# A change to a kernel

A Trainium2 kernel in Tile. Each change is traced through the code before it is run; then its result is given, and at the end why.

## The inputs

From the reference program:

~~~python
D_MODEL = 1024
BATCH = 1
SEQ = 256
DEPTH = 1
HEAD_DIM = 64
SB_HEADS = 8
MB_HEADS = 8
SB_WIDTH = SB_HEADS * HEAD_DIM
MB_WIDTH = MB_HEADS * HEAD_DIM
SB_QBLOCK = 128
MB_BLOCK = 256
MB_TOPK = 3
MB_QCHUNK = 64
REL_BUCKETS = 32
REL_MAX_DIST = 128
IN_WIDTH = 3 * SB_WIDTH + 3 * MB_WIDTH + 2 * D_MODEL
N_EXPERTS = 64
N_GROUPS = 8
TOPK_GROUPS = 4
TOPK_EXPERTS = 8
EXPERT_FF = 256
SHARED_FF = 256
ROUTED_SCALE = 2.5
MOE_ROW_BLOCK = 256
N_MOD = 6
EPS = 1e-6
NEG = -1e30
D_CONV = D_MODEL
CONV_WIDTH = 3
MLA_HEADS = 8
QK_NOPE = 128
QK_ROPE = 64
V_HEAD = 128
Q_LORA = 256
KV_LORA = 128
ROPE_THETA = 10000.0
Q_BLOCK = 128
MEM_LEN = 256
MEM_HEADS = 4
MEM_HEAD_DIM = D_MODEL // MEM_HEADS
N_EXPERTS_2 = 16
EXPERT_FF_2 = 1024
CAPACITY_FACTOR = 2
IN_COLS = 3 * D_CONV + Q_LORA + KV_LORA + QK_ROPE + 2 * D_MODEL
_drawn_inputs = setup_inputs
def setup_inputs(seed=0):
    out = dict(first_inputs(seed))
    for name, value in second_inputs(seed + 1).items():
        if name != "x":
            out[name + "_2"] = value
    return out
def setup_inputs(seed=0):
    import zlib
    import numpy as np
    out = dict(_drawn_inputs(seed))
    spreads = {}
    factors = {'norm_mix_g_2': 2.917,
     'conv_b_2': 4.249,
     'q_norm_g_2': 8.0,
     'kv_norm_g_2': 8.0,
     'b_gate_2': 8.0,
     'norm_mem_g_2': 8.0,
     'norm_memkv_g_2': 8.0,
     'norm_moe_g_2': 10.209,
     'norm_final_g_2': 8.031}
    for name, (base, spread) in spreads.items():
        noise = np.random.default_rng([zlib.crc32(name.encode()), seed]).standard_normal(out[name].shape)
        drawn = base * np.exp(spread * noise) if base else spread * noise
        out[name] = __import__('jax').numpy.asarray(drawn.astype(out[name].dtype))
    for name, factor in factors.items():
        out[name] = (out[name] * factor).astype(out[name].dtype)
    return out
~~~

## The kernel

This version passes the check below. Parts that the changes do not touch are left out, as marked.

~~~python
import math
from collections import deque
from contextlib import ExitStack, nullcontext
import numpy as np
import concourse.bass as bass
import concourse.tile as tile
from concourse import mybir
from concourse.masks import make_identity
F32 = mybir.dt.float32
F32R = mybir.dt.float32r
BF16 = mybir.dt.bfloat16
I32 = mybir.dt.int32
# ... lines 13 to 17 left out
P = 128
T = 256
D = 1024
KD = D // P
# ... lines 22 to 27 left out
def _group_pairs():
# ... lines 29 to 32 left out
    while s or p or q:
        for lst in ((p, p), (q, s if s else p) if q else (p, p)):
            g = [l.pop(0) for l in lst if l]
            if g:
                out.append(g)
# ... lines 38 to 41 left out
    if TAP is not None and name in TAP:
        nc.sync.dma_start(TAP[name], ap)
def body(tc, I, out):
    nc = tc.nc
    ctx = ExitStack()
    const = ctx.enter_context(tc.tile_pool(name="const", bufs=1))
# ... lines 48 to 52 left out
    def bank(tag="d"):
        return banks["pool"].tile([P, 512], F32, name="ps_" + tag, tag=tag, bufs=banks["bufs"][tag])
    def big(slot, shape, dt, name):
        return const.tile(shape, dt, name=name, tag=f"m{slot}")
# ... lines 57 to 59 left out
        def take():
            n[0] += 1
            return t[:, (n[0] - 1) % 4]
        return take
    lanes = deque()
    def ring_tile():
        w = big(lanes[0], [P, 2048], F32, "w")
        lanes.rotate(-1)
        return w
    def add_lanes(*ids):
        lanes.extend(ids)
    def drop_lanes(*ids):
        for i in ids:
            lanes.remove(i)
    def load(src):
        w = ring_tile()
        w = w[:, :src.shape[-1]]
        nc.sync.dma_start(w, src)
        return w
    def cload(name, shape, dt=F32, eng=None):
        t = const.tile(shape, dt, name="c_" + name)
        (eng or nc.scalar).dma_start(t, I[name])
        return t
    vec = cload("vec", list(I["vec"].shape), eng=nc.sync)
    xT = big(0, [P, KD, T], F32, "xT")
    def col(name, n):
        o = VEC[name]
        return vec[:, o:o + n]
    ident = const.tile([P, P], F32, name="ident")
    make_identity(nc, ident)
    ones = const.tile([P, P], F32, name="ones")
    nc.vector.memset(ones, 1.0)
    epsc = const.tile([P, 1], F32, name="epsc")
    nc.vector.memset(epsc, EPS)
    ident2 = const.tile([P, 64], F32, name="ident2")
    nc.vector.tensor_add(ident2, ident[:, :64], ident[:, 64:])
    ident32 = const.tile([P, 32], F32, name="ident32")
    nc.vector.tensor_add(ident32, ident2[:, :32], ident2[:, 32:])
    iota = col("iota", P)
    iotac = col("iotac", 1)
    slotc = lambda n: col("iotac" if n == 1 else f"slot{n}", 1)
    own = lambda n: col(f"own{n}", 2 * n)
# ... lines 102 to 107 stand in the diff
    mod = const.tile([P, 6, KD], F32, name="mod")
    def squares(pool, acc, src, ks, scale=None, eng=None):
        for k in ks:
            sq = acc if k == 0 else pool.tile([P, T], F32, name="sq", tag="t1", bufs=5)
            last = nc.scalar.activation(sq, src[:, k], AF.Square, scale=1.0 if scale is None else scale[:, k:k + 1])
            if k:
                (eng or nc.gpsimd).tensor_add(acc, acc, sq)
        return last
    def token_sums(acc):
        ps = bank("t")
        for b in range(2):
            nc.tensor.matmul(ps[:, b:b + 1], acc[:, b * P:(b + 1) * P], ones[:, :1], start=True, stop=True)
        return ps[:, :2]
    def rsqrt_of(pool, ms, width, after=None):
        n = ms.shape[-1]
        new = lambda name: pool.tile([P, n], F32, name=name, tag="t1" if n == T else "rs", bufs=5 if n == T else 8)
        m = new("ms")
        nc.vector.tensor_scalar(m, ms, 1.0 / width, EPS, op0=ALU.mult, op1=ALU.add)
        y = new("rs0")
        if after is not None:
            ld = nc.scalar.preload_act_table_set("natural_log_exp_and_others")
            order(ld, after)
        ln = nc.scalar.activation(y, m, AF.Ln)
        if after is not None:
            order(ln, ld)
        nc.scalar.activation(y, y, AF.Exp, scale=-0.5)
        t = new("rs1")
        nc.vector.tensor_mul(t, y, y)
        nc.vector.scalar_tensor_tensor(t, t, -0.5, m, op0=ALU.mult, op1=ALU.mult)
        r = pool.tile([P, n], F32, name="rstd", tag="rrow" if n == T else "rs", bufs=2 if n == T else 8)
        nc.vector.scalar_tensor_tensor(r, t, 1.5, y, op0=ALU.add, op1=ALU.mult)
        return r
    def rows(dst, r, tag="t"):
        ps = bank(tag)
        for b in range(2):
            nc.tensor.matmul(ps[:, b * P:(b + 1) * P], r[:, b:b + 1].to_broadcast([P, P]), ident, start=True, stop=True)
        nc.vector.tensor_copy(dst, ps[:, :T])
        return dst
    def order(late, early):
        tc.add_manual_dep(late.ins, early.ins.name,
                          mybir.DependencyInfo(mybir.DependencyClass.NoSync, mybir.DependencyReason.DATA),
                          reason="order")
# ... lines 150 to 164 left out
    def passes(k, region, hv, lv, ah, al, start, stop, tok=False):
        for u, (w, a) in enumerate(((hv, ah), (hv, al), (lv, ah))):
# ... lines 167 to 186 left out
    class Split:
        def __init__(self, *slots):
            self.slots = deque(slots)
        def chunk(self, w, nk, ncols, eng=nc.vector):
            hs, ls = [], []
            n2 = max(nk // 2, 1)
            for u in range(nk // n2):
# ... lines 194 to 197 left out
                hs.append(hi.rearrange("p (k n) -> p k n", k=n2))
                ls.append(lo.rearrange("p (k n) -> p k n", k=n2))
            return (lambda k, a, b: hs[k // n2][:, k % n2, a:b]), (lambda k, a, b: ls[k // n2][:, k % n2, a:b])
        def feat(self, src, ah, al, ncols, nk, evac, loaded=None, eng=nc.vector):
            hv, lv = self.chunk(load(src) if loaded is None else loaded, nk, ncols, eng)
# ... lines 203 to 210 left out
        def tok(self, src, ah, al, ncols, nk, evac, loaded=None, eng=nc.vector):
            hv, lv = self.chunk(load(src) if loaded is None else loaded, nk, ncols, eng)
# ... lines 213 to 225 left out
    add_lanes(17, 18, 19, 20, 5, 6, 10, 12, 13)
    sc = pa.tile([P, KD], F32, name="sc")
    nc.scalar.activation(sc, col("c", KD), AF.Silu)
# ... lines 229 to 231 left out
    def ada(ps, u, first, last, pair):
        for half in range(2):
            w = load(I["w_ada"][2 * pair + half]).rearrange("p (k n) -> p k n", k=4)
            for j in range(4):
                mm = nc.tensor.matmul(ps[32 * j:32 * j + 32], scz[:, 4 * half + j, 31 - u:63 - u], w[:, j],
                                 start=(first and half == 0), stop=(last and half == 1),
                                 tile_position=(0, 32 * j))
        return mm
# ... lines 240 to 251 left out
    wk = [load(I["w_mem_kv"][0])]
    nc.sync.dma_start(xT, I["xT"])
    def memk(i):
        SP.feat(None, hm_hi, hm_lo, 256, KD,
                lambda j, ps: nc.vector.tensor_mul(mem_k[:, 2 * i:2 * i + 2], ps,
                                                   rm[:, None, :].to_broadcast([P, 2, T])), loaded=wk[i])
    gm = col("norm_memkv_g", KD)
    for k in range(KD):
        nc.scalar.activation(hm_hi[:, k], hm[:, k], AF.Copy, scale=gm[:, k:k + 1])
        nc.vector.scalar_tensor_tensor(hm_lo[:, k], hm[:, k], gm[:, k:k + 1], hm_hi.bitcast(F32)[:, k],
                                       op0=ALU.mult, op1=ALU.subtract)
    acc = pa.tile([P, T], F32, name="acc", tag="acc", bufs=2)
    last = squares(pa, acc, hm, range(KD), eng=nc.vector)
    rmc = const.tile([P, 2], F32, name="rmc")
    nc.vector.tensor_copy(rmc, rsqrt_of(pa, token_sums(acc), D, last))
    rm = rows(pa.tile([P, T], F32, name="rm"), rmc)
    for k in range(KD):
        nc.gpsimd.tensor_scalar(hm[:, k], hm[:, k], gm[:, k:k + 1], 0.0, op0=ALU.mult, op1=ALU.add)
    flip = pa.tile([P, P], F32, name="flip", tag="flip")
    nc.gpsimd.memset(flip, 1.0)
    nc.gpsimd.affine_select(out=flip, in_=flip, pattern=[[1, P]], base=1 - P, channel_multiplier=1,
                            compare_op=ALU.is_equal, fill=0.0)
# ... lines 274 to 290 left out
    for i in range(4):
        mm = ada(ps_a, i, i == 0, i == 3, i)
        if i < 3:
            wk.append(load(I["w_mem_kv"][i + 1]))
# ... lines 295 to 299 left out
    bias = big(11, [P, 8, 256], F32, "bias")
    for i in range(4):
        ps = bank("t")
        f = nc.tensor.matmul(ps, flip, relU[:, 2 * i:2 * i + 2].rearrange("p a n -> p (a n)"), start=True, stop=True)
        order(f, mm)
        nc.vector.tensor_copy(bias[:, 2 * i:2 * i + 2].rearrange("p a n -> p (a n)"), ps)
    A1 = pa.tile([P, KD], F32, name="A1")
    nc.vector.scalar_tensor_tensor(A1, mod[:, 1], 1.0, col("norm1_g", KD), op0=ALU.add, op1=ALU.mult)
    h_hi = big(8, [P, KD, T], F32R, "h_hi")
    h_lo = big(9, [P, KD, T], F32R, "h_lo")
    for k in range(KD):
        nc.scalar.activation(xr[:, k], xr[:, k], AF.Identity, scale=A1[:, k:k + 1], bias=mod[:, 0, k:k + 1])
        split(xr[:, k], h_hi[:, k], h_lo[:, k])
    drop_lanes(5, 6, 10, 12, 13)
    wr = const.tile([P, KD, 64], F32, name="wr")
    nc.gpsimd.dma_start(wr, I["w_router"])
    rbias = const.tile([P, 64], F32, name="rbias")
    nc.gpsimd.dma_start(rbias, I["router_bias"].to_broadcast([P, 64]))
    caprow = const.tile([1, 64], F32, name="caprow")
    nc.gpsimd.dma_start(caprow, I["caprow"])
    qk = {}
    for nm, slot in (("sb", 3), ("mb", 4)):
        t = big(slot, [P, 8, T], F32, "qk_" + nm)
        qk["q_" + nm], qk["k_" + nm] = t[:, :4], t[:, 4:]
    v_all = big(10, [P, 4, 512], F32, "v")
    v_sb, v_mb = v_all[:, :2], v_all[:, 2:]
    def qk_chunk(nm, c, base):
        def evac(j, ps):
            nc.scalar.activation(qk[nm][:, 2 * c:2 * c + 2], ps, AF.Copy, scale=0.125 if nm[0] == "q" else 1.0)
        SP.feat(I["w_in"][base + c], h_hi, h_lo, 256, KD, evac)
    def v_chunk(v, c, base):
        def evac(j, ps):
            nc.scalar.copy(v[:, :, 256 * c:256 * c + 256], ps)
        SP.tok(I["w_in"][base + c], h_hi, h_lo, 256, KD, evac)
# ... lines 334 to 343 left out
    def more_ada():
        u = next(pairs, None)
        if u is not None:
            ada(ps_a2, u, u == 0, u == 7, 4 + u)
    def qkv(nm, v, base):
        for c in range(2):
            qk_chunk("q_" + nm, c, base)
        more_ada()
        for c in range(2):
            qk_chunk("k_" + nm, c, base + 2)
        more_ada()
        for c in range(2):
            v_chunk(v, c, base + 4)
# ... lines 357 to 359 left out
    nc.gpsimd.affine_select(out=ntri, in_=ntri, pattern=[[-1, P]], base=0, channel_multiplier=1,
                            compare_op=ALU.is_ge, fill=0.0)
# ... lines 362 to 369 left out
    def scores(lhs, rhs, n, i0, l0, nl, r0, nr, stop=True):
        pss = [bank("s").rearrange("p (h q) -> p h q", q=nr) for _ in range(2)]
        for i in range(n):
            for r in range(2):
                q = slice(64 * r, 64 * r + 64)
                nc.tensor.matmul(pss[r][:, i], lhs[q, i0 + i, l0:l0 + nl], rhs[q, i0 + i, r0:r0 + nr],
                                 start=(i == 0), stop=(stop and i == n - 1))
        return pss
    def softplus(ps, nq, name):
# ... lines 379 to 382 left out
        nc.scalar.activation(t, t, AF.Ln, bias=1.0)
        sp = (keep() if nq == P else spl()).rearrange("p (h q) -> p h q", q=nq)
        nc.vector.scalar_tensor_tensor(sp.rearrange("p h q -> p (h q)"), f, 0.0, t, op0=ALU.max, op1=ALU.add)
        nc.gpsimd.affine_select(out=sp, in_=sp, pattern=[[0, 512 // nq], [1, nq]], base=0, channel_multiplier=-1,
                                compare_op=ALU.is_gt, fill=0.0)
        return sp
    def stick(ps, nq):
        a = (keep() if nq == P else aTs()).rearrange("p (h q) -> p h q", q=nq)
        nc.scalar.activation(a, ps, AF.Exp)
        nc.gpsimd.affine_select(out=a, in_=a, pattern=[[0, 512 // nq], [1, nq]], base=0, channel_multiplier=-1,
                                compare_op=ALU.is_gt, fill=0.0)
        return a
    def av(nm, v, j, a0, a1):
        ps = bank("t").rearrange("p (a t) -> p a t", a=2)
# ... lines 397 to 405 left out
        split(ps, oc[nm][0][:, 2 * j:2 * j + 2], oc[nm][1][:, 2 * j:2 * j + 2])
# ... lines 407 to 423 left out
    def mb_p(n, i0, qb):
        nk = P * (qb + 1)
        pss = scores(qk["q_mb"], qk["k_mb"], n, i0, qb * P, P, 0, nk)
        ps_ = []
        for r in range(2):
            s = pa.tile([P, n, nk], F32, name="mb_s", tag="t512", bufs=3)
            nc.vector.tensor_add(s, pss[r], bias[:, 2 * i0 + r:2 * (i0 + n - 1) + r + 1:2, T - nk:])
            m = pa.tile([P, n], F32, name="mb_m", tag="mbm", bufs=4)
            nc.vector.reduce_max(m, s, axis=AX)
            nc.vector.tensor_scalar(m, m, -1.0, 0.0, op0=ALU.mult, op1=ALU.add)
            l = pa.tile([P, n], F32, name="mb_l", tag="mbl", bufs=4)
            for i in range(n):
                nc.scalar.activation(s[:, i], s[:, i], AF.Exp, bias=m[:, i:i + 1], accum_out=l[:, i:i + 1])
            nc.vector.reciprocal(l, l)
            p = (keep() if nk == P else spl()).rearrange("p (h q) -> p h q", h=n)
            for i in range(n):
                nc.gpsimd.tensor_scalar(p[:, i], s[:, i], l[:, i:i + 1], 0.0, op0=ALU.mult, op1=ALU.add)
            ps_.append(p)
# ... lines 442 to 444 left out
    for j in range(2):
        p1 = mb_p(2, 2 * j, 1)
        a0 = []
        for r in range(2):
            ps = bank("t").rearrange("p (h q) -> p h q", h=2)
            for i in range(2):
                nc.tensor.transpose(ps[:, i, :P], p0[r][:, 2 * j + i], ident)
                nc.tensor.transpose(ps[:, i, P:], p1[r][:, i, :P], ident)
            a = aTs().rearrange("p (h q) -> p h q", h=2)
            nc.vector.tensor_copy(a, ps)
            a0.append(a)
        ps = bank("t").rearrange("p (h q) -> p h q", h=4)
        for r in range(2):
            for i in range(2):
                nc.tensor.transpose(ps[:, 2 * r + i], p1[r][:, i, P:], ident)
# ... lines 460 to 462 left out
    add_lanes(10, 12, 13)
# ... lines 464 to 470 left out
    A2 = const.tile([P, KD], F32, name="A2")
    nc.vector.scalar_tensor_tensor(A2, mod[:, 4], 1.0, col("norm2_g", KD), op0=ALU.add, op1=ALU.mult)
    B2 = mod[:, 3]
    ps = bank("t")
    for k in range(KD):
        nc.tensor.matmul(ps[:, :64], B2[:, k:k + 1].to_broadcast([P, P]), wr[:, k], start=(k == 0),
                         stop=(k == KD - 1))
    b0 = const.tile([P, 64], F32, name="b0")
    nc.vector.tensor_copy(b0, ps[:, :64])
    wra = wr
    nc.vector.tensor_mul(wra, wr, A2[:, :, None].to_broadcast([P, KD, 64]))
# ... lines 482 to 488 left out
    for c in range(2):
        gts = []
        for u in range(2):
            gts.append(gmb().rearrange("p (a t) -> p a t", a=2))
# ... lines 493 to 500 left out
    for q in range(2):
        ps = bank("t")
        for k in range(4):
            nc.tensor.matmul(ps[:, k * P:(k + 1) * P], B2[:, 4 * q + k:4 * q + k + 1].to_broadcast([P, P]), ident,
                             start=True, stop=True)
        nc.vector.tensor_copy(b2row[:, q * 512:(q + 1) * 512], ps)
    hx = big(7, [P, KD, T + 1], F32, "hx")
    nc.vector.tensor_copy(hx[:, :, T], B2)
    h2 = hx[:, :, :T]
    acc = pa.tile([P, T], F32, name="acc", tag="acc", bufs=2)
    ps_lg = bank("s")
    for c in range(4):
        def ev_x(j, ps):
            for a in range(2):
                k = 2 * c + a
                nc.vector.scalar_tensor_tensor(xT[:, k], ps[:, a], mod[:, 2, k:k + 1], xT[:, k],
                                               op0=ALU.mult, op1=ALU.add)
        SP.feat(I["w_out"][c], m_hi, m_lo, 256, KD, ev_x)
        squares(pa, acc, xT, (2 * c, 2 * c + 1), eng=nc.vector if c == 3 else nc.gpsimd)
        for k in (2 * c, 2 * c + 1):
# ... lines 521 to 523 left out
            nc.scalar.activation(h2[:, k], xT[:, k], AF.Copy, scale=A2[:, k:k + 1])
# ... lines 525 to 530 left out
    r2c = const.tile([P, 2], F32, name="r2c")
# ... lines 532 to 534 left out
    ps = bank("t").rearrange("p (b e) -> p b e", b=2)
    score = const.tile([P, 2, 64], F32, name="score")
    for b in range(2):
        nc.tensor.matmul(ps[:, b, :64], lgT[:, b * P:(b + 1) * P], ident2, start=True, stop=True)
        nc.vector.scalar_tensor_tensor(score[:, b], ps[:, b, :64], r2[:, b:b + 1], b0, op0=ALU.mult, op1=ALU.add)
    r2row = rows(const.tile([P, T], F32, name="r2row"), r2)
# ... lines 541 to 543 left out
    pm = b2.enter_context(tc.tile_pool(name="pm", bufs=1))
# ... lines 545 to 547 left out
    for b in range(2):
        for q in range(2):
            ps = bank("cdug"[2 * b + q])
            for k in range(4):
                nc.tensor.transpose(ps[:, k * P:(k + 1) * P], h2[:, 4 * q + k, b * P:(b + 1) * P], ident)
            raws.append(ps)
# ... lines 554 to 564 left out
    nc.vector.tensor_add(choice, score, rbias[:, None, :].to_broadcast([P, 2, 64]))
    g8 = pm.tile([P, 16, 8], F32, name="g8")
    for b in range(2):
        for g in range(8):
            nc.vector.max(g8[:, 8 * b + g], choice[:, b, 8 * g:8 * g + 8])
    gs = pm.tile([P, 2, 16], F32, name="gs")
    nc.vector.memset(gs, 4.0 * NEG)
    nc.vector.tensor_add(gs[:, :, :8], g8[:, :, 0].rearrange("p (b g) -> p b g", b=2),
                         g8[:, :, 1].rearrange("p (b g) -> p b g", b=2))
    gt = pm.tile([P, 2, 8], F32, name="gt")
    gr = pm.tile([P, 2, 16], F32, name="gr")
    for b in range(2):
        nc.vector.max(gt[:, b], gs[:, b])
    nc.vector.memset(gt[:, :, 4:], 4.0 * NEG)
    for b in range(2):
        nc.vector.match_replace(gr[:, b], gt[:, b], gs[:, b], 8.0 * NEG)
    gm = pm.tile([P, 2, 8], F32, name="gm")
    nc.vector.tensor_tensor(gm, gr[:, :, :8], gs[:, :, :8], op=ALU.not_equal)
    gn = pm.tile([P, 2, 8], F32, name="gn")
    nc.vector.tensor_scalar(gn, gm, 1.0, -NEG, op0=ALU.subtract, op1=ALU.mult)
    v8 = lambda t: t.rearrange("p b (g e) -> p b g e", g=8)
    bg = lambda t: t[:, :, :, None].to_broadcast([P, 2, 8, 8])
    mc = pm.tile([P, 2, 64], F32, name="mc")
    nc.vector.tensor_mul(v8(mc), v8(choice), bg(gm))
    nc.vector.tensor_add(v8(mc), v8(mc), bg(gn))
    t8 = pm.tile([P, 2, 8], F32, name="t8")
    mr = pm.tile([P, 2, 64], F32, name="mr")
    for b in range(2):
        nc.vector.max(t8[:, b], mc[:, b])
        nc.vector.match_replace(mr[:, b], t8[:, b], mc[:, b], 8.0 * NEG)
    sel = pm.tile([P, 2, 64], F32, name="sel")
    nc.vector.tensor_tensor(sel, mr, mc, op=ALU.not_equal)
    selb = pm.tile([P, 2, 64], BF16, name="selb")
    nc.vector.tensor_copy(selb, sel)
    cc = pm.tile([64, 1], F32, name="cc")
    ps = bank("t").rearrange("p (u e) -> p u e", u=2)
    for b in range(2):
        nc.tensor.matmul(ps[:64, 0, :64], onesb[:, :64], selb[:, b], start=(b == 0), stop=(b == 1))
    for b in range(2):
        count_pe = nc.tensor.matmul(ps[:64, 1, :1], selb[:, b], onesb[:, :1], start=(b == 0), stop=(b == 1))
    nc.vector.tensor_copy(cc, ps[:64, 1, :1])
    crow = pm.tile([64, 64], F32, name="crow")
    nc.vector.tensor_copy(crow, ps[:64, 0, :64])
    gtr = pm.tile([64, 64], F32, name="gtr")
# ... lines 609 to 616 stand in the diff
    perm = pm.tile([64, 64], F32, name="perm")
    nc.vector.tensor_scalar(perm, iota[:64, :64], pos, 0.0, op0=ALU.is_equal, op1=ALU.add)
    permb = pm.tile([64, 64], BF16, name="permb")
    nc.vector.tensor_copy(permb, perm)
    ec = pm.tile([64, 2, 32], F32, name="ec")
    nc.vector.tensor_copy(ec[:, 0], iotac[:64].to_broadcast([64, 32]))
    nc.vector.tensor_copy(ec[:, 1], cc.to_broadcast([64, 32]))
    ps = bank("t").rearrange("p (u n) -> p u n", u=2)
    for u in range(2):
        idx_pe = nc.tensor.matmul(ps[:32, u, :64], ec[:, u], perm, start=True, stop=True)
    idx = pm.tile([1, 64], I32, name="idx")
    idx_dve = nc.vector.tensor_copy(idx, ps[:1, 0, :64])
    cso = pm.tile([1, 64], F32, name="cso")
    nc.vector.tensor_copy(cso, ps[:1, 1, :64])
    wt = pm.tile([P, 2, 64], F32, name="wt")
    nc.vector.tensor_mul(wt, score, sel)
    ws = pm.tile([P, 2], F32, name="ws")
    nc.vector.reduce_sum(ws, wt, axis=AX)
    nc.vector.reciprocal(ws, ws)
    for b in range(2):
        nc.vector.tensor_scalar(wt[:, b], wt[:, b], ws[:, b:b + 1], 2.5, op0=ALU.mult, op1=ALU.mult)
    ps = bank("t")
    nc.tensor.matmul(ps[:64, :T], selb[:, 0], before, start=True, stop=False)
    nc.tensor.matmul(ps[:64, P:T], selb[:, 1], before[:, :P], start=False, stop=True)
# ... lines 641 to 647 stand in the diff
    rkT = pm.tile([64, T], F32, name="rkT")
    nc.vector.scalar_tensor_tensor(rkT, ps[:64, :T], 1.0, selT, op0=ALU.add, op1=ALU.mult)
    nc.vector.tensor_scalar(rkT, rkT, 1.0, 0.0, op0=ALU.subtract, op1=ALU.add)
    rkTb = pm.tile([64, T], BF16, name="rkTb")
    nc.vector.tensor_copy(rkTb, rkT)
    over = pm.tile([1, 64], F32, name="over")
    nc.vector.tensor_tensor(over, cso, caprow, op=ALU.is_gt)
    flag = pm.tile([1, 1], F32, name="flag")
    nc.vector.reduce_max(flag, over, axis=AX)
    flagi = pm.tile([1, 1], I32, name="flagi")
    nc.vector.tensor_copy(flagi, flag)
    ps = bank("t").rearrange("p (u b n) -> p u b n", u=2, b=2)
    for b in range(2):
        nc.tensor.matmul(ps[:, 0, b, :64], rkT[:, b * P:(b + 1) * P], perm, start=True, stop=True)
        nc.tensor.matmul(ps[:, 1, b, :64], wT[:, b * P:(b + 1) * P], perm, start=True, stop=True)
    rkS = pm.tile([P, 2, 64], F32, name="rkS")
    nc.vector.tensor_copy(rkS, ps[:, 0, :, :64])
    wS = pm.tile([P, 2, 64, 2], F32R, name="wS")
    nc.scalar.copy(wS[:, :, :, 0], ps[:, 1, :, :64])
    nc.vector.tensor_sub(wS[:, :, :, 1], ps[:, 1, :, :64], wS.bitcast(F32)[:, :, :, 0])
    capc = pm.tile([64, 1], F32, name="capc")
    lt = pm.tile([64, 2], F32, name="lt")
    nc.vector.tensor_scalar(lt[:, 0:1], pos, float(N1), float(CAP1 - CAP2), op0=ALU.is_lt, op1=ALU.mult)
    nc.vector.tensor_scalar(lt[:, 1:2], pos, float(N1 + N2), float(CAP2 - CAP4), op0=ALU.is_lt, op1=ALU.mult)
    nc.vector.tensor_add(capc, lt[:, 0:1], lt[:, 1:2])
    nc.vector.tensor_scalar(capc, capc, float(CAP4), 0.0, op0=ALU.add, op1=ALU.add)
    wov = pm.tile([64, T], F32, name="wov")
# ... lines 675 to 705 stand in the diff
        mem_v = big(5, [P, 2, D], F32, "mem_v")
        for c in range(4):
            w = wv[c].rearrange("p (k n) -> p k n", k=KD)
            for b in range(2):
                ps = bank("d")
                for k in range(KD):
                    nc.tensor.matmul(ps[:, :256], hm[:, k, b * P:(b + 1) * P], w[:, k], start=(k == 0),
# ... lines 713 to 720 stand in the diff
            for a in range(2):
                o = (2 * j + a) * P
                for f in range(2):
                    nc.tensor.matmul(ps[:, a], w[:, f, o:o + P], sgl[:, f], start=(f == 0), stop=(f == 1))
            nc.vector.tensor_add(y1[:, 2 * j:2 * j + 2], ps, y1[:, 2 * j:2 * j + 2])
    add_lanes(16)
    xgs, yys = deque((3, 4)), deque((14, 15))
    def eload(tensor, reg, half):
        w = ring_tile()
        src = tensor[bass.ds(reg, 1)] if half is None else tensor[bass.ds(reg, 1), half]
# ... lines 731 to 745 stand in the diff
        xgs.rotate(1)
        for q in range(KD // 2):
            ps = bank("g").rearrange("p (a s) -> p a s", a=2)
            for a in range(2):
                k = 2 * q + a
                for b in range(2):
                    m = G[:, b].rearrange("p g s -> p (g s)")
                    nc.tensor.matmul(ps[:, a], ht_hi[:, b, k * P:(k + 1) * P], m, start=(b == 0), stop=False)
# ... lines 754 to 760 stand in the diff
        regs, first = [], []
        for j in range(n):
            with tc.issue_after(issued[-8]) if len(issued) >= 8 else nullcontext():
                regs.append(nc.sync.value_load(idx[0:1, i0 + j:i0 + j + 1], min_val=0, max_val=63))
            first.append(eload(I["w_gu"], regs[j], 0))
        ps = bank("t")
        for j in range(n):
            c = permb[:, i0 + j:i0 + j + 1]
            nc.tensor.matmul(ps[cap * j:cap * (j + 1), :T],
                             bass.AP(tensor=c.tensor, offset=c.offset, ap=[c.ap[0], [0, cap]]), rkTb,
                             start=True, stop=True, **tp(j))
        S = pe.tile([P, T], F32R, name="S", tag="S")
        nc.vector.tensor_scalar(S, ps[:, :T], slotc(n), 0.0, op0=ALU.is_equal, op1=ALU.add)
        ps = bank("t")
        for b in range(2):
            nc.tensor.matmul(ps[:, :2 * n], G[:, b], wS[:, b, i0:i0 + n].rearrange("p e u -> p (e u)"),
                             start=(b == 0), stop=(b == 1))
        wsl = pe.tile([P, 1], F32, name="wsl", tag="wsl")
        if n > 1:
            wm = pe.tile([P, 2 * n], F32, name="wm", tag="wm")
            nc.vector.tensor_mul(wm, ps[:, :2 * n], own(n))
            nc.vector.reduce_sum(wsl, wm, axis=AX)
        else:
            nc.vector.reduce_sum(wsl, ps[:, :2], axis=AX)
        pg = bank("u")
        for half in range(2):
            ws = [w.rearrange("p (k n) -> p k n", k=4)
# ... lines 788 to 796 stand in the diff
        nc.vector.scalar_tensor_tensor(act, pg[:, 256:], wsl, sl, op0=ALU.mult, op1=ALU.mult)
        pt = bank("t")
        for f in range(2):
            nc.tensor.transpose(pt[:, f * P:(f + 1) * P], act[:, f * P:(f + 1) * P], ident)
        aT = pe.tile([P, 2, P], F32, name="aT2", tag="aT2")
        nc.scalar.copy(aT.rearrange("p f s -> p (f s)"), pt[:, :256])
        wd = [eload(I["w_down_e"], r, None).rearrange("p (f n) -> p f n", f=2) for r in regs]
        yy = big(yys[0], [P, 2, D], F32R, "yy")
        yys.rotate(1)
        yh, yl = yy[:, 0], yy[:, 1]
        for h in range(2):
            py = bank("y")
            for f in range(2):
                for j in range(n):
                    nc.tensor.matmul(py[cap * j:cap * (j + 1)], aT[:, f, cap * j:cap * (j + 1)],
                                     wd[j][:, f, h * 512:(h + 1) * 512], start=(f == 0), stop=(f == 1), **tp(j))
            split(py, yh[:, h * 512:(h + 1) * 512], yl[:, h * 512:(h + 1) * 512])
        for q in range(KD // 2):
            ps = bank("c").rearrange("p (a t) -> p a t", a=2)
            for a in range(2):
                k = 2 * q + a
                nc.tensor.matmul(ps[:, a], yh[:, k * P:(k + 1) * P], S, start=True, stop=False)
                nc.tensor.matmul(ps[:, a], yl[:, k * P:(k + 1) * P], S, start=False, stop=True)
            if i0 == GROUP_PAIRS[0][0][0]:
# ... lines 821 to 846 stand in the diff
        with tc.For_i(0, 64, 1) as e:
            wc = pe.tile([P, 2], F32, name="wc", tag="wsl2")
            nc.sync.dma_start(wc, wov_d[bass.ds(e, 1)].rearrange("e (b p) -> p (e b)", p=P))
            ws = [eload(I["w_gu"], e, half).rearrange("p (k n) -> p k n", k=4) for half in range(2)]
            wd = eload(I["w_down_e"], e, None).rearrange("p (f n) -> p f n", f=2)
            aT = pe.tile([P, 2, T], F32, name="aTf", tag="yy")
            for b in range(2):
                pg = bank("u")
                for k in range(KD):
                    nc.tensor.matmul(pg, h2[:, k, b * P:(b + 1) * P], ws[k // 4][:, k % 4],
                                     start=(k == 0), stop=(k == KD - 1))
                sl = pe.tile([P, 256], F32, name="slf", tag="sl")
                nc.scalar.activation(sl, pg[:, :256], AF.Silu)
                act = pe.tile([P, 256], F32, name="actf", tag="act")
                nc.vector.scalar_tensor_tensor(act, pg[:, 256:], wc[:, b:b + 1], sl, op0=ALU.mult, op1=ALU.mult)
                pt = bank("t").rearrange("p (f s) -> p f s", f=2)
                for f in range(2):
                    nc.tensor.transpose(pt[:, f, :P], act[:, f * P:(f + 1) * P], ident)
                nc.vector.tensor_copy(aT[:, :, b * P:(b + 1) * P], pt[:, :, :P])
            for q in range(KD // 2):
                ps = bank("c").rearrange("p (a t) -> p a t", a=2)
                for a in range(2):
                    k = 2 * q + a
                    for f in range(2):
                        nc.tensor.matmul(ps[:, a], wd[:, f, k * P:(k + 1) * P], aT[:, f], start=(f == 0),
                                         stop=(f == 1))
                nc.vector.tensor_add(y1[:, 2 * q:2 * q + 2], ps, y1[:, 2 * q:2 * q + 2])
    del issued[:]
    for gp in GROUP_PAIRS[FB:]:
        expert_pair(gp, slots(gp))
    tap(nc, "y1", y1)
    b2.close()
    b3 = ExitStack()
    open_banks(b3, "b3", d=2, s=3, t=3)
    drop_lanes(2, 10, 11, 12, 13, 20)
    SP = Split(3, 4, 14)
    pb = b3.enter_context(tc.tile_pool(name="pb", bufs=1))
    cos2 = pb.tile([P, T], F32, name="cos2")
    nc.gpsimd.dma_start(cos2, I["cos"])
    sin2 = pb.tile([P, T], F32, name="sin2")
    nc.gpsimd.dma_start(sin2, I["sin"])
    fg = col("final_g", KD)
    fgm = pb.tile([P, KD], F32, name="fgm")
# ... lines 890 to 892 left out
    def scaled_split(k, g):
        nc.scalar.activation(h_hi[:, k], xT[:, k], AF.Copy, scale=g[:, k:k + 1])
        nc.vector.scalar_tensor_tensor(h_lo[:, k], xT[:, k], g[:, k:k + 1], h_hi.bitcast(F32)[:, k],
                                       op0=ALU.mult, op1=ALU.subtract)
    for k in range(KD):
        nc.vector.scalar_tensor_tensor(xT[:, k], y1[:, k], mod[:, 5, k:k + 1], xT[:, k], op0=ALU.mult, op1=ALU.add)
        scaled_split(k, fgm)
    acc, acc2 = [pb.tile([P, T], F32, name="acc", tag="acc", bufs=2) for _ in range(2)]
# ... lines 901 to 909 left out
    rb = r12r[:, None, :].to_broadcast([P, 2, T])
    def rope(dst, ps, n, cs, sn):
# ... lines 912 to 915 left out
        nc.vector.tensor_mul(dst, ps, cs[:, None, :].to_broadcast([P, n, T]))
        nc.gpsimd.tensor_mul(sw, sw, sn[:, None, :].to_broadcast([P, n, T]))
# ... lines 918 to 936 left out
    def conv():
        for c in range(4):
# ... lines 939 to 942 left out
            def ev_v(j, ps):
# ... lines 944 to 946 left out
                for a in range(2):
# ... lines 948 to 950 left out
                    nc.scalar.activation(y, vp[:, a, 1:T + 1], AF.Identity, scale=cw(1),
                                         bias=col("conv_b", KD)[:, k:k + 1])
                    nc.vector.scalar_tensor_tensor(y, vp[:, a, 0:T], cw(0), y, op0=ALU.mult, op1=ALU.add)
                    nc.vector.scalar_tensor_tensor(y, vp[:, a, 2:T + 2], cw(2), y, op0=ALU.mult, op1=ALU.add)
# ... lines 955 to 958 left out
            SP.feat(I["w_in2"][c], h_hi, h_lo, 256, KD,
                    lambda j, ps: nc.vector.tensor_mul(xc, ps, r12sq[:, None, :].to_broadcast([P, 2, T])))
            yield
            SP.feat(I["w_in2"][8 + c], h_hi, h_lo, 256, KD, ev_v)
            yield
            SP.feat(I["w_in2"][4 + c], h_hi, h_lo, 256, KD, ev_gb)
            yield
    cv = conv()
    for _ in range(2):
        next(cv)
    def low_norm(src, g, nk, width, into):
        r = rstd_of(pb, src, nk, width)
        for k in range(nk):
            hk = pb.tile([P, T], F32, name="hk", tag="t1", bufs=5)
            nc.vector.scalar_tensor_tensor(hk, src[:, k], g[:, k:k + 1], r, op0=ALU.mult, op1=ALU.mult)
# ... lines 974 to 978 left out
    next(cv)
# ... lines 980 to 986 left out
    wk = load(I["w_ukv"])
# ... lines 988 to 993 left out
    def softmax(pool, ps, scale):
        m = pool.tile([P, 2], F32, name="sm_m", tag="smm", bufs=4)
        nc.vector.reduce_max(m, ps, axis=AX)
        nc.vector.tensor_scalar(m, m, -scale, 0.0, op0=ALU.mult, op1=ALU.add)
        l = pool.tile([P, 2], F32, name="sm_l", tag="sml", bufs=4)
        p = tsm().rearrange("p (b n) -> p b n", b=2)
        for b in range(2):
            nc.scalar.activation(p[:, b], ps[:, b], AF.Exp, bias=m[:, b:b + 1], scale=scale,
                                 accum_out=l[:, b:b + 1])
        nc.vector.reciprocal(l, l)
        for b in range(2):
            nc.gpsimd.tensor_scalar(p[:, b], p[:, b], l[:, b:b + 1], 0.0, op0=ALU.mult, op1=ALU.add)
        return p
    def flipped(p):
        pt = bank("t").rearrange("p (c q) -> p c q", c=2)
        for c in range(2):
            for b in range(2):
                nc.tensor.transpose(pt[:, c, b * P:(b + 1) * P], p[:, b, c * P:(c + 1) * P], ident)
# ... lines 1012 to 1014 left out
    for h in range(8):
        ps = bank("s").rearrange("p (b n) -> p b n", b=2)
# ... lines 1017 to 1021 left out
        next(cv, None)
# ... lines 1023 to 1027 left out
    for _ in cv:
        pass
    r1r = rows(pb.tile([P, T], F32, name="r1r"), r1)
    for k in range(KD):
        nc.vector.scalar_tensor_tensor(xT[:, k], xT[:, k], fg[:, k:k + 1], r1r, op0=ALU.mult, op1=ALU.mult)
# ... lines 1033 to 1035 left out
    add_lanes(13)
    for c in range(4):
        s = slice(2 * c, 2 * c + 2)
        gc_, gm_ = [t512().rearrange("p (a t) -> p a t", a=2) for _ in range(2)]
        def ev_sg(dst, c0):
            def f(j, ps):
                nc.vector.tensor_mul(dst, ps, rb)
                for a in range(2):
                    nc.scalar.activation(dst[:, a], dst[:, a], AF.Sigmoid,
                                         bias=col("b_gate", 16)[:, c0 + a:c0 + a + 1])
# ... lines 1046 to 1056 left out
    add_lanes(7, 20)
# ... lines 1058 to 1068 left out
    add_lanes(11, 12)
# ... lines 1070 to 1075 left out
        ps = bank("s").rearrange("p (b n) -> p b n", b=2)
# ... lines 1077 to 1090 left out
    for c in range(4):
        SP.feat(I["w_mem_q"][c], h_hi, h_lo, 256, KD,
                lambda j, ps: nc.vector.tensor_mul(qm[:, 2 * c:2 * c + 2], ps, rmr[:, None, :].to_broadcast([P, 2, T])))
# ... lines 1094 to 1117 left out
    r3 = const.tile([P, 2], F32, name="r3")
# ... lines 1119 to 1123 left out
    ps = bank("t").rearrange("p (b e) -> p b e", b=2)
    lg2 = const.tile([P, 2, E2], F32, name="lg2")
    for b in range(2):
        nc.tensor.matmul(ps[:, b, :E2], lgT[:, b * P:(b + 1) * P], ident4, start=True, stop=True)
        nc.vector.tensor_scalar(lg2[:, b], ps[:, b, :E2], r3[:, b:b + 1], 0.0, op0=ALU.mult, op1=ALU.add)
# ... lines 1129 to 1131 left out
    pm = b4.enter_context(tc.tile_pool(name="pm2", bufs=1))
    pe = b4.enter_context(tc.tile_pool(name="pe2", bufs=2))
    add_lanes(3, 4, 14, 6)
    mx = pm.tile([P, 2], F32, name="mx")
    nc.vector.reduce_max(mx, lg2, axis=AX)
    nc.vector.tensor_scalar(mx, mx, -1.0, 0.0, op0=ALU.mult, op1=ALU.add)
    aff = pm.tile([P, 2, E2], F32, name="aff")
    sm = pm.tile([P, 2], F32, name="sm")
    for b in range(2):
        nc.scalar.activation(aff[:, b], lg2[:, b], AF.Exp, bias=mx[:, b:b + 1], accum_out=sm[:, b:b + 1])
    nc.vector.reciprocal(sm, sm)
    for b in range(2):
        nc.vector.tensor_scalar(aff[:, b], aff[:, b], sm[:, b:b + 1], 0.0, op0=ALU.mult, op1=ALU.add)
    ps = bank("t")
    for b in range(2):
        nc.tensor.transpose(ps[:E2, b * P:(b + 1) * P], aff[:, b], ident)
# ... lines 1148 to 1161 left out
    nc.vector.tensor_tensor_scan(rkT, selT, zero, 0.0, op0=ALU.add, op1=ALU.add)
    nc.vector.tensor_mul(rkT, rkT, selT)
    nc.vector.tensor_scalar(rkT, rkT, 1.0, 0.0, op0=ALU.subtract, op1=ALU.add)
# ... lines 1165 to 1167 left out
    nc.vector.tensor_copy(identb, ident[:E2, :E2])
    ps = bank("t").rearrange("p (b e) -> p b e", b=2)
    for b in range(2):
        nc.tensor.transpose(ps[:, b, :E2], rkT[:, b * P:(b + 1) * P], ident[:E2, :E2])
    rkS = pm.tile([P, 2, E2], F32, name="rkS2")
    nc.vector.tensor_copy(rkS, ps[:, :, :E2])
    G = big(15, [P, 2, E2, C2E], F32R, "G2")
    for b in range(2):
        nc.vector.tensor_tensor(G[:, b], iota[:, None, :C2E].to_broadcast([P, E2, C2E]),
                                rkS[:, b, :, None].to_broadcast([P, E2, C2E]), op=ALU.is_equal)
    Gf = G.rearrange("p b e s -> p b (e s)")
# ... lines 1179 to 1181 left out
    ps = bank("t").rearrange("p (q n) -> p q n", q=4)
# ... lines 1183 to 1188 left out
    nc.vector.tensor_mul(wq, ps[:, :, :8], own(4)[:, None, :].to_broadcast([P, 4, 8]))
    wqs = pm.tile([P, 4], F32, name="wqs")
    nc.vector.reduce_sum(wqs, wq, axis=AX)
    ps = bank("t").rearrange("p (e q) -> p e q", e=4)
    for e in range(4):
        rep = pm.tile([P, 4, 32], F32, name=f"rep{e}")
        nc.vector.tensor_copy(rep, ident[:, None, 32 * e:32 * e + 32].to_broadcast([P, 4, 32]))
# ... lines 1196 to 1200 left out
    for b in range(2):
        for q in range(2):
            ps = bank("t")
            for k in range(4):
                nc.tensor.transpose(ps[:, k * P:(k + 1) * P], h3[:, 4 * q + k, b * P:(b + 1) * P], ident)
            o = slice(q * 512, (q + 1) * 512)
            nc.scalar.activation(ht_hi[:, b, o], ps, AF.Copy, scale=r3[:, b:b + 1])
            nc.vector.scalar_tensor_tensor(ht_lo[:, b, o], ps, r3[:, b:b + 1], ht_hi.bitcast(F32)[:, b, o],
                                           op0=ALU.mult, op1=ALU.subtract)
    xga, xgb = big(5, [P, 4, 512], F32, "xga"), big(10, [P, 4, 512], F32, "xgb")
    xg = [(xga, xgb)[k // 4][:, k % 4] for k in range(KD)]
    for k in range(KD):
        ps = bank("g")
# ... lines 1214 to 1216 left out
        (nc.scalar.copy if k % 2 else nc.vector.tensor_copy)(xg[k], ps)
    add_lanes(8, 9, 1)
    y2 = big(2, [P, KD, T], F32, "y2")
    for e in range(E2):
        ps = bank("t")
# ... lines 1222 to 1225 left out
        nc.vector.tensor_scalar(S, ps[:, :T], slotc(4), 0.0, op0=ALU.is_equal, op1=ALU.add)
        pg = bank("u")
        for k in range(KD):
            w = load(I["w_gu2"][e, k])
            for j in range(4):
                nc.tensor.matmul(pg[32 * j:32 * j + 32], xg[k][:, 32 * e:32 * e + 32], w[:, 512 * j:512 * j + 512],
                                 start=(k == 0), stop=(k == KD - 1), tile_position=(0, 32 * j))
        sl = pe.tile([P, 256], F32, name="sl", tag="sl")
        nc.scalar.activation(sl, pg[:, :256], AF.Silu)
        act = pe.tile([P, 256], F32, name="act", tag="act")
        nc.vector.scalar_tensor_tensor(act, pg[:, 256:], wsl[:, e % 4, e // 4:e // 4 + 1], sl,
                                       op0=ALU.mult, op1=ALU.mult)
        pt = bank("t").rearrange("p (f s) -> p f s", f=2)
        for f in range(2):
            nc.tensor.transpose(pt[:, f, :P], act[:, f * P:(f + 1) * P], ident)
        aT = pe.tile([P, 2, P], F32, name="aT2", tag="aT2")
        nc.scalar.copy(aT, pt[:, :, :P])
        py = bank("y")
        for v in range(4):
            w = load(I["w_down2"][e, v]).rearrange("p (f n) -> p f n", f=2)
# ... lines 1246 to 1268 left out
    of = big(10, [P, KD, T], F32, "of")
    for k in range(KD):
        nc.vector.scalar_tensor_tensor(of[:, k], xT[:, k], col("norm_final_g", KD)[:, k:k + 1], r,
                                       op0=ALU.mult, op1=ALU.mult)
# ... lines 1273 to 1300 left out
def layout(inp):
# ... lines 1302 to 1305 left out
    def addv(name, a):
        VEC[name] = sum(c.shape[1] for c in cols)
        cols.append(a)
    addv("c", g["c"][0].reshape(P, KD))
    addv("b_ada", g["b_ada"][0].reshape(6, P, KD).transpose(1, 0, 2).reshape(P, 48))
    for nm in ("norm1_g", "norm2_g"):
        addv(nm, g[nm][0].reshape(P, KD))
    addv("final_g", g["final_g"].reshape(P, KD))
    for nm in ("norm_mix_g", "norm_mem_g", "norm_memkv_g", "norm_moe_g"):
        addv(nm, g[nm + "_2"][0].reshape(P, KD))
# ... lines 1316 to 1345 left out
    for n in (2, 4):
        cap = P // n
        addv(f"slot{n}", (pidx % cap)[:, None].astype(np.float32))
        addv(f"own{n}", (pidx[:, None] // cap == np.arange(2 * n)[None] // 2).astype(np.float32))
# ... lines 1350 to 1359 left out
    o["w_gate_sh"] = _chunks(g["w_gate_sh"][0], KD, 256, True)[0]
    o["w_up_sh"] = _chunks(g["w_up_sh"][0], KD, 256, True)[0]
# ... lines 1362 to 1376 left out
def kernel(**inputs):
    import concourse.bacc as bacc
    from concourse.bass_utils import run_bass_kernel_spmd
# ... lines 1380 to 1389 left out
~~~

## The check

Each version is built for the chip and then run in the instruction-level simulator with its race detector on. The run must end, and the outputs must be finite and agree with the reference within bounds. A version can fail by a data race, a semaphore race, a deadlock, NaN or inf, wrong values, a read of memory that it has not written, or a refusal by the build. The simulator fills memory that was never written with NaN and refuses most reads of bytes that still belong to an earlier tile. Tile gives a tile its slot at its first write; tiles of one tag take their slots in the order in which the code first writes them, while other ready work may be reordered; a deadlock over slots is found when the kernel is built. The race detector takes semaphore waits and drains, with what follows from them, as order. Queue order serves between TensorE's matmuls and transposes, except in the row-tile case below; on another engine it does not order a compute instruction's write after an earlier compute instruction's read, whatever the distance. It also counts as data races, when nothing orders them, two engines on one PSUM bank and 32-partition quadrant, reads included; two matmuls from different row tiles of one tiling mode into one bank and quadrant; and two Pool instructions in which different Q7 cores both read or both write the same 16 partitions, the cores being counted from each operand's start partition. A wait on an engine's compute instruction covers its earlier compute instructions. Most reads of SBUF or PSUM bytes last written under another tensor's name are refused, padding included.

## Change 1, to the kernel above

~~~diff
--- before.py
+++ after.py
@@ -102,6 +102,10 @@
     before = const.tile([P, T], BF16, name="before")
     nc.gpsimd.memset(before, 1.0)
     nc.gpsimd.affine_select(out=before, in_=before, pattern=[[1, T]], base=0, channel_multiplier=-1,
+                            compare_op=ALU.is_gt, fill=0.0)
+    after = const.tile([64, 64], F32, name="after")
+    nc.gpsimd.memset(after, 1.0)
+    nc.gpsimd.affine_select(out=after, in_=after, pattern=[[-1, 64]], base=0, channel_multiplier=1,
                             compare_op=ALU.is_gt, fill=0.0)
     onesb = const.tile([P, P], BF16, name="onesb")
     nc.vector.memset(onesb, 1.0)
@@ -609,8 +613,7 @@
     nc.vector.tensor_scalar(gtr, crow, cc, 0.0, op0=ALU.is_gt, op1=ALU.add)
     same = pm.tile([64, 64], F32, name="same")
     nc.vector.tensor_scalar(same, crow, cc, 0.0, op0=ALU.is_equal, op1=ALU.add)
-    nc.gpsimd.affine_select(out=same, in_=same, pattern=[[-1, 64]], base=0, channel_multiplier=1,
-                            compare_op=ALU.is_gt, fill=0.0)
+    nc.vector.tensor_mul(same, same, after)
     nc.vector.tensor_add(gtr, gtr, same)
     pos = pm.tile([64, 1], F32, name="pos")
     nc.vector.reduce_sum(pos, gtr, axis=AX)
@@ -641,7 +644,7 @@
     ps2 = bank("t").rearrange("p (u t) -> p u t", u=2)
     for b in range(2):
         nc.tensor.transpose(ps2[:64, 0, b * P:(b + 1) * P], sel[:, b], ident)
-        nc.tensor.transpose(ps2[:64, 1, b * P:(b + 1) * P], wt[:, b], ident)
+        rank_pe = nc.tensor.transpose(ps2[:64, 1, b * P:(b + 1) * P], wt[:, b], ident)
     sw = pm.tile([64, 2, T], F32, name="sw")
     nc.vector.tensor_copy(sw, ps2[:64])
     selT, wT = sw[:, 0], sw[:, 1]
@@ -675,31 +678,27 @@
     nc.vector.scalar_tensor_tensor(wov, rkT, capc, wT, op0=ALU.is_ge, op1=ALU.mult)
     wov_d = dram.tile([64, T], F32, name="wov_d")
     nc.gpsimd.dma_start(wov_d, wov)
-    shared = []
-    for u, nm in enumerate(("w_gate_sh", "w_up_sh")):
-        w = load(I[nm]).rearrange("p (k n) -> p k n", k=KD)
-        for a in range(2):
-            with tc.issue_after(count_pe.ins) if u or a else nullcontext():
-                with tc.issue_after(idx_pe.ins) if u else nullcontext():
-                    ps = bank(("y", "y", "c", "d")[2 * u + a])
-                    for k in range(KD):
-                        nc.tensor.matmul(ps[:, :T + 1], w[:, k, a * P:(a + 1) * P], hx[:, k], start=(k == 0),
-                                         stop=(k == KD - 1))
-            shared.append(ps)
-    def shared_act():
-        sgl = pm.tile([P, 2, T], F32, name="sgl")
-        for u in range(2):
-            for a in range(2):
-                ps = shared[2 * u + a]
-                b = pm.tile([P, 1], F32, name=f"bc{u}{a}")
-                nc.vector.tensor_copy(b, ps[:, T:T + 1])
-                t = pe.tile([P, T], F32, name="sgt", tag="act")
-                nc.vector.tensor_mul(t, ps[:, :T], r2row)
-                if u == 0:
-                    nc.scalar.activation(sgl[:, a], t, AF.Silu, bias=b)
-                else:
-                    nc.vector.scalar_tensor_tensor(sgl[:, a], t, b, sgl[:, a], op0=ALU.add, op1=ALU.mult)
-        return sgl
+    sgl = pm.tile([P, 2, T], F32, name="sgl")
+    sgb = pm.tile([P, 2, 2], F32, name="sgb")
+    def shared(u, a):
+        ps = bank("y")
+        w = shw[u].rearrange("p (k n) -> p k n", k=KD)
+        for k in range(KD):
+            nc.tensor.matmul(ps[:, :T + 1], w[:, k, a * P:(a + 1) * P], hx[:, k], start=(k == 0), stop=(k == KD - 1))
+        return ps
+    def shared_act(u, a, ps):
+        b = sgb[:, u, a:a + 1]
+        nc.vector.tensor_copy(b, ps[:, T:T + 1])
+        t = pe.tile([P, T], F32, name="sgt", tag="act")
+        nc.vector.tensor_mul(t, ps[:, :T], r2row)
+        if u == 0:
+            nc.scalar.activation(sgl[:, a], t, AF.Silu, bias=b)
+        else:
+            nc.vector.scalar_tensor_tensor(sgl[:, a], t, b, sgl[:, a], op0=ALU.add, op1=ALU.mult)
+    shw = [load(I[nm]) for nm in ("w_gate_sh", "w_up_sh")]
+    gate = [shared(0, 0)]
+    with tc.issue_after(rank_pe.ins):
+        gate.append(shared(0, 1))
     mem_v = None
     def values():
         nonlocal mem_v
@@ -713,8 +712,7 @@
                                      stop=(k == KD - 1))
                 nc.scalar.activation(mem_v[:, b, 256 * c:256 * c + 256], ps[:, :256], AF.Copy, scale=rmc[:, b:b + 1])
                 yield
-    vals = values()
-    def shared_down(sgl):
+    def shared_down():
         w = load(I["w_down_sh"]).rearrange("p (f n) -> p f n", f=2)
         for j in range(4):
             ps = bank("d").rearrange("p (a t) -> p a t", a=2)
@@ -731,15 +729,16 @@
         issued.append(nc.sync.dma_start(w, src.rearrange("e p n -> p (e n)")).ins)
         return w
     issued = []
+    g_dve = []
     def slots(groups):
         G = pe.tile([P, 2, 2, P], F32R, name="G", tag="G")
         for g, (i0, n) in enumerate(groups):
             cap = P // n
             for b in range(2):
-                nc.vector.tensor_tensor(
+                g_dve[:] = [nc.vector.tensor_tensor(
                     G[:, b, g].rearrange("p (e s) -> p e s", e=n),
                     iota[:, None, :cap].to_broadcast([P, n, cap]),
-                    rkS[:, b, i0:i0 + n, None].to_broadcast([P, n, cap]), op=ALU.is_equal)
+                    rkS[:, b, i0:i0 + n, None].to_broadcast([P, n, cap]), op=ALU.is_equal)]
         return G
     def expert_pair(groups, G):
         xg = big(xgs[0], [P, KD, 2 * P], F32, "xg")
@@ -754,7 +753,10 @@
                     nc.tensor.matmul(ps[:, a], ht_lo[:, b, k * P:(k + 1) * P], m, start=False, stop=(b == 1))
             nc.scalar.copy(xg[:, 2 * q:2 * q + 2], ps)
         for g, (i0, n) in enumerate(groups):
-            expert_group(i0, n, G[:, :, g], xg[:, :, g * P:(g + 1) * P])
+            gate1 = expert_group(i0, n, G[:, :, g], xg[:, :, g * P:(g + 1) * P])
+            if g == 0:
+                first = gate1
+        return first
     def expert_group(i0, n, G, xg):
         cap = P // n
         tp = lambda j: dict(tile_position=(0, cap * j)) if n > 1 else {}
@@ -788,9 +790,11 @@
                   for w in (first if half == 0 else [eload(I["w_gu"], r, 1) for r in regs])]
             for k in range(4):
                 for j in range(n):
-                    nc.tensor.matmul(pg[cap * j:cap * (j + 1)], xg[:, 4 * half + k, cap * j:cap * (j + 1)],
+                    mm = nc.tensor.matmul(pg[cap * j:cap * (j + 1)], xg[:, 4 * half + k, cap * j:cap * (j + 1)],
                                      ws[j][:, k], start=(half == 0 and k == 0), stop=(half == 1 and k == 3),
                                      **tp(j))
+                    if half == 0 and k == 0 and j == 0:
+                        gate1 = mm
         sl = pe.tile([P, 256], F32, name="sl", tag="sl")
         nc.scalar.activation(sl, pg[:, :256], AF.Silu)
         act = pe.tile([P, 256], F32, name="act", tag="act")
@@ -821,26 +825,38 @@
                 nc.vector.tensor_copy(y1[:, 2 * q:2 * q + 2], ps)
             else:
                 nc.vector.tensor_add(y1[:, 2 * q:2 * q + 2], ps, y1[:, 2 * q:2 * q + 2])
+        return gate1
     G = slots(GROUP_PAIRS[0])
-    sgl = shared_act()
+    with tc.issue_after(g_dve[0].ins):
+        for a in range(2):
+            shared_act(0, a, gate[a])
+    fill = {0: 2, 1: 3, 2: 1, 3: 3, 4: 0, 5: 2}
+    free = {1: (10,), 3: (11, 12), 5: (13, 2)}
+    def pieces():
+        for a in range(2):
+            shared_act(1, a, shared(1, a))
+            yield
+        shared_down()
+        yield
+        yield from values()
+    todo = pieces()
     add_lanes(5, 4, 15)
     for i, gp in enumerate(GROUP_PAIRS[:FB]):
-        expert_pair(gp, G)
+        first = expert_pair(gp, G)
         if i == 0:
             drop_lanes(5, 4, 15)
-            shared_down(sgl)
-        else:
-            next(vals, None)
-        if i in (3, 5, 7):
-            add_lanes(10 + (i - 3) // 2)
+        with tc.issue_after(first.ins):
+            for _ in range(fill.get(i, 0)):
+                next(todo, None)
+        add_lanes(*free.get(i, ()))
         if i + 1 < FB:
             G = slots(GROUP_PAIRS[i + 1])
-    for _ in vals:
+    for _ in todo:
         pass
-    add_lanes(13, 2)
-    for k in range(KD):
-        nc.gpsimd.tensor_mul(h2[:, k], h2[:, k], r2row)
-        nc.scalar.activation(h2[:, k], h2[:, k], AF.Identity, bias=B2[:, k:k + 1])
+    with tc.issue_after(first.ins):
+        for k in range(KD):
+            nc.gpsimd.tensor_mul(h2[:, k], h2[:, k], r2row)
+            nc.gpsimd.tensor_scalar(h2[:, k], h2[:, k], B2[:, k:k + 1], 0.0, op0=ALU.add, op1=ALU.add)
     tap(nc, "h2", h2)
     fl = nc.values_load(flagi[0:1, 0:1], min_val=0, max_val=1)
     with tc.If(fl > 0):
~~~

### Trace

1. Hunks in order.
- New const `after` [64,64] F32, Pool memset and affine_select; `same` is now multiplied by it on VectorE instead of being masked by Pool.
- `count_pe`/`idx_pe` lose their printed users; `rank_pe` names the second transpose into `ps2`.
- The shared expert: four held banks ("y","y","c","d") become `shared(u, a)`, always tag "y". `sgl` and `sgb` come from `pm`. `shw` loads both weights; gate runs early, up runs later.
- `vals` and the argument of `shared_down` go.
- `slots` records its last instruction in `g_dve`; `expert_group` and `expert_pair` return a gate matmul.
- The pair loop draws from `todo` by `fill` and frees lanes by `free`; the final bias on `h2` moves to Pool.

2. `after`: pattern [[-1,64]], multiplier 1, `is_gt`, fill 0.0. The value is p − j, so ones stand where p > j. The removed select had the same pattern, base and fill on `same`. A 0/1 product gives the same ties. Both operands are F32 in SBUF and start at partition 0. `after` is written before its read under its own name, and closes.

3. `sgb[:, u, a:a+1]`: each (u, a) has its own column, written by `tensor_copy` before `activation` or `scalar_tensor_tensor` reads it. `sgl[:, a]` is written by SiLU at u=0 and read and rewritten at u=1. All of these operands are SBUF or one PSUM input on VectorE, which is legal. `T + 1` = 257 columns is 1028 bytes, inside one 2 KiB bank.

4. Generator count. `pieces` yields 2 (up) + 1 (down) + 8 (`values`, c by b) = 11. Fill is 2+3+1+3+0+2 = 11.
- i=0: up a=0 and a=1.
- i=1: down, c0b0, c0b1; then lane 10 is added.
- i=2: c1b0. i=3: c1b1, c2b0, c2b1; then lanes 11 and 12.
- i=5: c3b0, c3b1; then 13 and 2, after the last read of `hm`.

If `wv[c]` sits in slots 10 to 13, as the old `add_lanes(10 + (i - 3) // 2)` indicates (its assignment is left out), each lane is freed after its last reader. `mem_v` takes slot 5 at i=1, after `drop_lanes(5, 4, 15)`. This place closes on the printed lines.

5. The weight that is now held. `shw = [load(I[nm]) for nm in ("w_gate_sh", "w_up_sh")]` takes two ring tiles, and `ring_tile` uses `big(lanes[0], ...)` followed by `lanes.rotate(-1)`. Each tag `m{slot}` in `const` has one slot (`bufs=1`). Question: is the lane under `w_up_sh` handed out again before the lines that read it?

6. Lanes at that point. The printed adds and drops leave 17, 18, 19, 20 after `drop_lanes(5, 6, 10, 12, 13)`; `add_lanes(10, 12, 13)` follows. Slots 10 to 13 are added later again in this phase, and 16, 5, 4, 15 are added after `shw`, so those seem not to be in the ring at `shw`. Intermediate lane lines are left out, so four is an inference. With four lanes in order a, b, c, d: gate goes to a, up to b, and the ring stands c, d, a, b. `add_lanes(16)` and `add_lanes(5, 4, 15)` append: c, d, a, b, 16, 5, 4, 15. In general, with L lanes at `shw`, the L-th later load takes the up lane, because additions go behind it.

7. Loads in pair 0. `_group_pairs` first pops from `(p, p)`; lines before the loop are left out, but two groups of n=2 is the printed first trip. Per group: `eload(I["w_gu"], regs[j], 0)` for j=0,1 are loads 1 and 2; the half-1 loads are 3 and 4; the `wd` loads are 5 and 6. The second group brings loads 7 to 12. Load 4 takes lane b, which still holds `w_up_sh`. Even with L somewhat larger, up to 12, the hit falls inside this pair; a pair of two singles would make 6 loads.

8. What load 4 must wait for. The old tile's slot is released only after all its accessors. Those include `shared(1, 0)` and `shared(1, 1)`, traced in `next(todo, None)` after `first = expert_pair(gp, G)` returns. So load 4's DMA waits on the last up matmul. Could the scheduler simply run the up matmuls early? `tc.issue_after(first.ins)` holds them only behind the first gate matmul of pair 0, and that one needs only load 1. By this edge alone they could run in time.

9. The bank decides that question. `shared` does `ps = bank("y")`. Tag "y" is first written in code order: gate[0], gate[1], then `py = bank("y")` in `expert_group`, two per group and four in pair 0, then the up tiles. So an up tile is first written after the four `py` tiles.

`py` matmuls read `aT`, which comes from `act`, which needs `pg`. `pg` closes at `half == 1 and k == 3`, with `ws` from the half-1 eloads. Load 4 is the half-1 weight for j=1.

10. Closing the chain: load 4 waits for `shared(1, 1)`; `shared(1, 1)` waits behind `py` of group 0; that `py` waits for `pg`; `pg` waits for load 4. If L were larger, with the hit on a `wd` or second-group load, the later `py` tiles depend on that load just the same. More buffers for "y" do not help, since the order of first writes is the obstacle. Later loads of lane b also queue up behind load 4.

11. Did the old code have this? There `w` for u=1 was loaded and its matmuls were traced before the pair loop, with banks "c" and "d". Every reader of the ring tile stood ahead of the next taker of its lane, so the release needed nothing from the experts.

12. Remaining places. `shared_act(0, a)` is traced before pair 0, so the two gate banks have readers ahead of `py` and can be released; `issue_after(g_dve[0].ins)` only orders VectorE work behind `slots`. The Pool `tensor_scalar` on `h2` reads and writes SBUF, legal for GpSimd. The last `issue_after(first.ins)` names a TensorE instruction while the block holds only Pool work, so it adds no edge.

13. Weighing: arithmetic, names and lane frees hold. The held `w_up_sh` lies in a one-slot lane that pair 0 claims before its readers can take a "y" bank. The cycle does not depend on timing, and a slot cycle is found when the kernel is built. The forecast is a deadlock; the residual doubt is the left-out lane lines.

Verdict before the run: it deadlocks (chance of passing: 8 in 100).

### Result

The version deadlocked.

~~~text
DeadlockException: Deadlock detected!
Tile G_3594 (needed by I-3595, InstTensorTensor from kernel.py::738) is waiting for a slot of tag 'G' (without tag= or offset=, a tile's tag is its name) of pool 'pe' (bufs=2); all of that tag's slots are held by G_2967, G_3261.
Tile w_3066 (needed by I-3067, InstDMACopy from kernel.py::729) is waiting for a slot of tag 'm19' of pool 'const' (bufs=1); all of that tag's slots are held by w_2947.
Tile ps_g_3277 (needed by I-3278, InstMatmult from kernel.py::752) is waiting for a slot of tag 'g' of pool 'psum_b2' (bufs=1); all of that tag's slots are held by ps_g_3267.
If the tiles on a line above must be live at the same time, raise bufs= for their tag or give some of them another tag.
  line 1401, in kernel: with tile.TileContext(nc) as tc:
~~~

## Trying a fix

Steps 5 to 10 found it: `w_3066` (I-3067) waits for `m19`, held by `w_2947`, likely `w_up_sh`; the `G_3594` and `ps_g_3277` waits likely follow. The up weight needs its lane only after pair 0's loads, so `pieces` should load it.

~~~diff
--- before.py
+++ after.py
@@ -696,5 +696,5 @@
         else:
             nc.vector.scalar_tensor_tensor(sgl[:, a], t, b, sgl[:, a], op0=ALU.add, op1=ALU.mult)
-    shw = [load(I[nm]) for nm in ("w_gate_sh", "w_up_sh")]
+    shw = [load(I["w_gate_sh"])]
     gate = [shared(0, 0)]
     with tc.issue_after(rank_pe.ins):
@@ -834,4 +834,5 @@
     free = {1: (10,), 3: (11, 12), 5: (13, 2)}
     def pieces():
+        shw.append(load(I["w_up_sh"]))
         for a in range(2):
             shared_act(1, a, shared(1, a))
~~~

The up weight now takes its lane after every load of pair 0 and after `drop_lanes(5, 4, 15)`; both readers are traced before the next load, so no earlier `py` tile waits on it. The appended lanes keep their distance in loads from pair 0, and the ring only shifts by one place later. No tile is added. A race or space fault hidden by the deadlock remains possible, but the printed lines show none. Chance of passing: 85 in 100.

The patched version passed the check.

The run confirms that loading the up weight in `pieces` removes the deadlock, and that no other fault stops the check; the patched version was not run on a chip. The patch cures the fault. It gives up the up weight's early load; the up matmuls stay filler work. The numbers in the message name `w_2947` without the left-out lane lines. If each tile and each instruction takes one number, as in `w_3066` and I-3067, the 19 numbers between `w_2947` and `G_2967` are the up weight's DMA, the two gate tiles of tag "y" and their sixteen matmuls, so `w_2947` is `w_up_sh`.

## Why change 1 failed

The check's rule decides: a tile gets its slot at its first write, and tiles of one tag are first written in code order. A lane of one slot passes on only after every reader of its old tile, and no reader may depend on the lane's next taker. Before the change, both readers of the up weight stood directly after its load, in banks "c" and "d", ahead of the pair loop.

On a chip. The build stops while the instructions are being ordered, so no program exists and nothing reaches a chip.

The trace in hindsight. The forecast was right, and by the real cause. Steps 5 and 8 to 10 decided it. Step 6's four lanes are marked there as an inference, and "Load 4 takes lane b" in step 7 rests on it; the message does not give the load's place in the pair, so the number stays open. Step 7's two groups of n=2 rests on left-out lines too; step 10 covers later hits within the pair. Step 4's count, 11 pieces against a fill of 11, holds. The patched version passes with only the place of the up load changed, which bears the cause out. That lanes 10 to 13 hold `wv[c]` in step 4 still rests on left-out lines.

To carry over. When a change moves the readers of a ring-loaded tile behind later loads, count the loads between its load and its last reader against the lanes, and check whether those readers wait, by data, an order edge, a bank or a slot, for work that needs the lane's next load.
